# A change to a kernel

A Trainium2 kernel in Tile. Each change is traced through the code before it is run; then its result is given, and at the end why.

## The inputs

From the reference program:

~~~python
D_MODEL = 1024
BATCH = 1
SEQ = 256
DEPTH = 2
N_EVEN = (DEPTH + 1) // 2
N_ODD = DEPTH // 2
EPS = 1e-6
GDN_HEADS = D_MODEL // 256
GDN_DK = 128
GDN_DV = 128
GDN_CONV = 4
GDN_CHUNK = 64
SB_HEADS = D_MODEL // 128
SB_DH = 64
SB_BLOCK = 128
RET_HEADS = D_MODEL // 256
RET_DK = 256
RET_DV = 512
RET_CHUNK = 128
ROPE_BASE = 10000.0
FFN_HIDDEN = ((8 * D_MODEL // 3 + 255) // 256) * 256
GDN_QK = GDN_HEADS * GDN_DK
GDN_VW = GDN_HEADS * GDN_DV
SB_W = SB_HEADS * SB_DH
HYB_SPLITS = (GDN_QK, GDN_QK, GDN_VW, GDN_VW, GDN_HEADS, GDN_HEADS, SB_W, SB_W, SB_W)
HYB_IN = sum(HYB_SPLITS)
CONV_CH = 2 * GDN_QK + GDN_VW
MIX_W = GDN_VW + SB_W
RET_QK = RET_HEADS * RET_DK
RET_VW = RET_HEADS * RET_DV
RET_SPLITS = (RET_QK, RET_QK, RET_VW, RET_VW)
RET_IN = sum(RET_SPLITS)
MIX_WIDTH = D_MODEL
LRU_WIDTH = MIX_WIDTH // 2
LRU_BLOCKS = 8
LRU_BLOCK_DIM = LRU_WIDTH // LRU_BLOCKS
CONV_WIDTH = 4
LRU_C = 8.0
N_HEADS = 8
HEAD_DIM = (MIX_WIDTH - LRU_WIDTH) // N_HEADS
def setup_inputs(seed=0):
    out = dict(first_inputs(seed))
    for name, value in second_inputs(seed + 1).items():
        if name != "x":
            out[name + "_2"] = value
    return out
def setup_inputs(seed=0):
    import zlib
    import numpy as np
    out = dict(_drawn_inputs(seed))
    spreads = {}
    factors = {'sb_q_norm': 4.908,
     'sb_k_norm': 5.047,
     'lru_ba_2': 24.877,
     'lru_bx_2': 8.0,
     'cmp_pos_k_2': 33.556,
     'cmpk_b1_2': 50.342,
     'cmpk_b2_2': 64.0,
     'cmp_pos_v_2': 4.536,
     'cmpv_b1_2': 6.725,
     'cmpv_b2_2': 4.46,
     'gn_lru_g_2': 5.456,
     'gn_nsa_g_2': 5.116}
    for name, (base, spread) in spreads.items():
        noise = np.random.default_rng([zlib.crc32(name.encode()), seed]).standard_normal(out[name].shape)
        drawn = base * np.exp(spread * noise) if base else spread * noise
        out[name] = __import__('jax').numpy.asarray(drawn.astype(out[name].dtype))
    for name, factor in factors.items():
        out[name] = (out[name] * factor).astype(out[name].dtype)
    return out
~~~

## The kernel

This version passes the check below. Parts that the changes do not touch are left out, as marked.

~~~python
import numpy as np
import contextlib
import concourse.bass as bass
import concourse.tile as tile
from concourse import mybir
D, T, HID, NE = 1024, 256, 2816, 22
PAR = []
for _l in range(2):
    PAR += [(f"ada_b{_l}", 48), (f"nm{_l}", 8), (f"nf{_l}", 8)]
PAR += [("hconv", 48), ("sbq", 1), ("sbk", 1)]
for _l in range(2):
    PAR += [(f"bin{_l}", 16), (f"cw{_l}", 16), (f"cb{_l}", 4), (f"ba{_l}", 4), (f"bx{_l}", 4),
# ... lines 13 to 41 left out
def constants():
# ... lines 43 to 56 left out
    G = {}
# ... lines 58 to 70 left out
    R = {}
# ... lines 72 to 85 left out
    N = {}
# ... lines 87 to 102 left out
def _const_arrays():
    arrs, at = {}, {}
# ... lines 105 to 110 left out
        at[name] = o
    return arrs, at
def pack(I):
    I = {k: np.asarray(v) for k, v in I.items()}
    A, _ = _const_arrays()
# ... lines 116 to 124 left out
    order = []
# ... lines 126 to 138 left out
    fm, tm, gt, wo, bd, cw1 = [], [], [], [], [], []
# ... lines 140 to 148 left out
    for l in range(2):
# ... lines 150 to 178 left out
        par[f"posk{l}"] = np.concatenate([I["cmp_pos_k_2"][l].T] * 2)
        par[f"posv{l}"] = np.concatenate([I["cmp_pos_v_2"][l].T] * 2)
# ... lines 181 to 187 left out
    A["sec_fm"], A["sec_tm"], A["sec_g"] = np.stack(fm), np.stack(tm), np.stack(gt)
    A["sec_out"], A["sec_bd"], A["cmp_w1"] = np.stack(wo), np.stack(bd), np.stack(cw1)
    A["par"] = np.concatenate([par[n] for n, _ in PAR], axis=1)
    A["row"] = np.concatenate([row[n] for n, _ in ROW])[None]
    A["lnrow"] = np.stack([np.stack([I[n][l] for n in ("ln1_g_2", "ln1_b_2", "ln2_g_2", "ln2_b_2")]) for l in range(2)])
# ... lines 193 to 199 stand in the diff
U32 = mybir.dt.uint32
BF16 = mybir.dt.bfloat16
F16 = mybir.dt.float16
AF = mybir.ActivationFunctionType
ALU = mybir.AluOpType
PSUM = bass.MemoryType.PSUM
# ... lines 206 to 211 stand in the diff
        for o in others:
            next(o, None)
    for o in others:
        for _ in o:
            pass
def twice(steps):
    for _ in steps:
        next(steps, None)
        yield
class Body:
    def __init__(self, tc, I, out, stages=ALL_STAGES):
        self.tc, self.nc, self.I, self.out, self.stages = tc, tc.nc, I, out, stages
        self.at = _const_arrays()[1]
# ... lines 225 to 230 left out
    def con(self, name, t=None, table="k_base"):
        o, w = self.at[table][name]
        return (self.BASE if t is None else t)[:, o:o + w]
    def load_const(self, pool, table, after=None):
# ... lines 235 to 238 left out
    def load(self, t, a, after=None):
        if after is None:
            self.nc.scalar.dma_start(t, a)
        else:
            with self.tc.issue_after(after.ins):
# ... lines 244 to 251 stand in the diff
        hi = self.HL.tile([128, 1024], F32R, name="whi", tag="whi")
        lo = self.HL.tile([128, 1024], F32R, name="wlo", tag="wlo")
        with self.behind("act"):
            self.last_hi = self.nc.scalar.activation(hi[:, :n], src, AF.Copy)
        with self.behind("dve"):
            self.last_split = self.nc.vector.tensor_sub(lo[:, :n], src, hi[:, :n].bitcast(F32))
        return hi, lo
    def behind(self, engine):
        n, ins = self.fence[engine]
        self.fence[engine] = (n - 1, ins)
        return self.tc.issue_after(ins) if 0 <= n < self.FENCED else contextlib.nullcontext()
    def units(self, ap, n):
        for i in range(0, n, 2):
            t = self.load2(ap[i:i + 2])
            for j in range(2):
                yield self.split(t[:, j, :])
    def fm_product(self, out, unit):
        nc = self.nc
        whi, wlo = unit
        for k in range(8):
            a, b = whi[:, k * 128:(k + 1) * 128], wlo[:, k * 128:(k + 1) * 128]
            nc.tensor.matmul(out, a, self.hhi[:, k, :], start=(k == 0), stop=False)
            nc.tensor.matmul(out, a, self.hlo[:, k, :], start=False, stop=False)
            nc.tensor.matmul(out, b, self.hhi[:, k, :], start=False, stop=(k == 7))
    def tm_product(self, outs, unit, j, kc, cols, nunits):
        nc = self.nc
        whi, wlo = unit
# ... lines 279 to 288 left out
    def narrow(self, W, w, n):
        nc = self.nc
        hi = W.tile([128, 8 * n], F32R, name="nhi", bufs=1)
        lo = W.tile([128, 8 * n], F32R, name="nlo", bufs=1)
# ... lines 293 to 304 left out
        for ti in range(2):
            nc.tensor.transpose(out[:, ti, :], t[:, ti * 128:(ti + 1) * 128], self.ident[0:n, 0:n])
        yield out
    def out_product(self, outs, unit, ahi, alo, first, last, tis=(0, 1), halves=(0, 1)):
        nc = self.nc
        whi, wlo = unit
        for ti in tis:
            xh, xl = ahi[:, ti * 128:(ti + 1) * 128], alo[:, ti * 128:(ti + 1) * 128]
            for half in halves:
                s = slice(half * 512, half * 512 + 512)
                nc.tensor.matmul(outs[ti][half], xh, whi[:, s], start=first, stop=False)
                nc.tensor.matmul(outs[ti][half], xh, wlo[:, s], start=False, stop=False)
            for half in halves:
                s = slice(half * 512, half * 512 + 512)
                nc.tensor.matmul(outs[ti][half], xl, whi[:, s], start=False, stop=last)
    def out_tail(self, acc, tail):
        for ti in range(2):
            for half in range(2):
                for i, (unit, ahi, alo) in enumerate(tail):
                    self.out_product(acc, unit, ahi, alo, False, i == len(tail) - 1, tis=(ti,), halves=(half,))
    def acc4(self):
        return [[self.ps([128, 512], "a") for _ in range(2)] for _ in range(2)]
    def rsqrt(self, pool, src, n, scale, eps, name):
        nc = self.nc
        r = pool.tile([128, n], F32, name=name)
        nc.vector.tensor_scalar(r, src, scale, eps, op0=ALU.mult, op1=ALU.add)
        nc.gpsimd.tensor_tensor(r, r, self.con("mhalf")[:, 0:1].to_broadcast([128, n]), op=ALU.pow)
        return r
    def rsqrt2(self, pool, halves, eps, name):
        nc = self.nc
        r = pool.tile([128, 1], F32, name=name)
# ... lines 336 to 342 stand in the diff
            if k % 8 == 0:
                p4 = {i: self.ps([128, 2, 2, 128]) for i in range(k, min(k + 8, nk), 2)}
                for ti in range(2):
                    for i, p in p4.items():
                        for q in range(2):
                            if diag is None:
                                nc.tensor.transpose(p[:, q, ti, :], src(ti, i + q), self.ident)
                            else:
                                nc.tensor.matmul(p[:, q, ti, :], src(ti, i + q), diag[ti], start=True, stop=True)
            pv = p4[k].rearrange("p a b c -> p a (b c)")
            d = slice(first + k, first + k + 2)
            if scale is None:
# ... lines 355 to 361 stand in the diff
                                               scale=scale[:, c:c + 1])
                dve = nc.vector.tensor_copy(hi[:, d, :], f)
                nc.vector.tensor_sub(lo[:, d, :], f, hi[:, d, :].bitcast(F32))
# ... lines 365 to 382 stand in the diff
        self.rms = []
        for ti in range(2):
            ss = P.tile([128, 2], F32, name="nss", tag="nss")
            for half in range(2):
                s = slice(half * 512, half * 512 + 512)
                x = self.X[:, ti, s]
                t = P.tile([128, 512], F32, name="gres", tag="gres")
                if acc is not None:
                    nc.vector.tensor_mul(t, acc[ti][half], gt[:, s])
                    nc.vector.tensor_add(x, x, t)
                if norm:
                    nc.scalar.activation(t, x, AF.Square, scale=1.0 / 32, accum_out=ss[:, half:half + 1])
# ... lines 395 to 399 left out
    def mod_norm(self, gain, sc, sh):
# ... lines 401 to 407 left out
        self.to_fm(lambda ti, k: self.X[:, ti, k * 128:(k + 1) * 128], 8, self.hhi, self.hlo, scale=g, bias=sh,
                   diag=self.rms)
        self.rms = []
    def ada_steps(self, l, groups, paired=False, pool=None):
        nc = self.nc
        mod = self.mod.setdefault(l, {})
        for i in groups:
            mod[i] = self.MOD.tile([128, 8], F32, name=f"mod{l}_{i}")
        order = [(i, c) for c in range(0, 8, 2) for i in groups] if paired else [(i, c) for i in groups for c in range(0, 8, 2)]
        for i, c in order:
            m, j = mod[i], i * 8 + c
            t2 = self.load2(self.I["ada"][l, j:j + 2]) if pool is None else None
            for q in range(2):
# ... lines 421 to 425 left out
                nc.vector.scalar_tensor_tensor(t, t, 1.0, self.crow, op0=ALU.mult, op1=ALU.mult,
                                               accum_out=m[:, c + q:c + q + 1])
# ... lines 428 to 431 left out
        t = self.GT.tile([128, 1024], F32, name="gt", tag="gt")
        for half in range(2):
# ... lines 434 to 440 left out
    def out_all(self, acc, ap, hi, lo, n, first=0):
        U = {}
        order = [(first + i) % n for i in range(n)]
# ... lines 444 to 452 left out
        self.out_tail(acc, [(U[c], hi[c], lo[c]) for c in order[-2:]])
    def hyb(self):
        nc, tc, I = self.nc, self.tc, self.I
        m = self.mod[0]
        self.mod_norm(self.par("nm0"), m[1], m[0])
        with tc.tile_pool(name="hy", bufs=1) as P, tc.tile_pool(name="hw", bufs=2) as W:
# ... lines 459 to 471 left out
            def conv(p, ch, dst):
# ... lines 473 to 476 left out
                acc = W.tile([128, 256], F32, name="cacc")
# ... lines 478 to 483 left out
            def squares(ss, src, cols, n):
                s = W.tile([128, 256], F32, name="sqr")
                nc.scalar.activation(s, src, AF.Square)
                def sums():
# ... lines 488 to 519 left out
            def others():
# ... lines 521 to 583 left out
            gt = self.gate_row(0, 2)
            self.new_m()
            mhi, mlo = self.mhi, self.mlo
            self.gdn_out(P, O[0], norms[0], vb0[0], sg, mhi, mlo)
            acc = self.acc4()
            hi = [mhi[:, c, :] for c in range(4)] + [shi[:, c, :] for c in range(4)]
            lo = [mlo[:, c, :] for c in range(4)] + [slo[:, c, :] for c in range(4)]
# ... lines 591 to 598 left out
        nc.scalar.activation(ax, ax, AF.Exp, scale=-1.0)
# ... lines 600 to 605 left out
        nc.scalar.activation(ax, ax, AF.Ln, bias=self.con("one"))
# ... lines 607 to 632 left out
        tri, ident = self.con("tri"), self.ident
# ... lines 634 to 641 left out
        D, LT, AT, X, XT, vb = [], [], [], [], [], []
# ... lines 643 to 746 left out
        pv = self.ps([128, 4, 128], "a")
# ... lines 748 to 834 left out
        nc, I = self.nc, self.I
        m = self.mod[l]
        self.mod_norm(self.par(f"nf{l}"), m[4], m[3])
        with self.tc.tile_pool(name="ff", bufs=2) as W:
# ... lines 839 to 842 left out
    def ffn_loop(self, l, extra, W):
        nc, I = self.nc, self.I
        gt = None
        acc = self.acc4()
        raw_out, prev = None, None
        tail = []
        for j in range(23):
            if j < 22:
# ... lines 851 to 856 left out
                a = W.tile([128, 256], F32, name="fa")
                nc.scalar.activation(a, p[:, 0, :], AF.Silu)
                nc.vector.tensor_mul(a, a, p[:, 1, :])
                ahi = W.tile([128, 256], F32R, name="fah", bufs=3)
                alo = W.tile([128, 256], F32R, name="fal", bufs=3)
# ... lines 862 to 864 left out
            if prev is not None:
                i, ro, ahi, alo = prev
# ... lines 867 to 873 left out
        for _ in extra:
            pass
        gt = self.gate_row(l, 5)
        self.out_tail(acc, tail)
        self.x_norm(acc, gt, norm=(l == 0))
    def ret(self, ada=()):
        nc, tc, I = self.nc, self.tc, self.I
        m = self.mod[1]
        self.mod_norm(self.par("nm1"), m[1], m[0])
        with tc.tile_pool(name="re", bufs=1) as P, tc.tile_pool(name="rw", bufs=2) as W:
# ... lines 884 to 916 left out
            for h in range(4):
# ... lines 918 to 920 left out
                v = W.tile([128, 2, 512], F32, name="rv")
# ... lines 922 to 930 left out
                for ti in range(2):
                    next(extra, None)
                    d = W.tile([128, 512], F32, name="rdump", tag="rsil")
                    nc.vector.scalar_tensor_tensor(d, o[:, ti, h, :], 1.0, o[:, ti, h, :], op0=ALU.mult, op1=ALU.mult,
                                                   accum_out=ss[:, ti, h:h + 1])
# ... lines 936 to 950 left out
            gt = self.gate_row(1, 2)
            acc = self.acc4()
            self.out_all(acc, I["ret_out"], [ohi[:, c, :] for c in range(16)], [olo[:, c, :] for c in range(16)], 16)
            self.x_norm(acc, gt)
    def mix(self, l):
        nc, tc, I = self.nc, self.tc, self.I
        self.x_to_h()
        par = lambda n: self.par(f"{n}{l}")
        with tc.tile_pool(name="mx", bufs=1) as P, tc.tile_pool(name="mw", bufs=2) as W:
# ... lines 960 to 962 left out
            bias = par("bin")
# ... lines 964 to 969 left out
            gw = P.tile([128, 192], F32, name="sgw")
# ... lines 971 to 1023 left out
            for part in (0, 1):
# ... lines 1025 to 1035 left out
                acc = [[self.ps([128, 512]) for _ in range(2)] for _ in range(2)]
                c0 = 4 * part
                self.out_all(acc, I["sec_out"][l, c0:c0 + 4], [yhi[:, c0 + c, :] for c in range(4)],
                             [ylo[:, c0 + c, :] for c in range(4)], 4)
                for ti in range(2):
                    for half in range(2):
                        s = slice(half * 512, half * 512 + 512)
                        rc = r[:, ti:ti + 1]
                        if part == 0:
                            nc.vector.tensor_scalar(z[:, ti, s], self.X[:, ti, s], ALPHA, None, op0=ALU.mult)
                            nc.vector.scalar_tensor_tensor(z[:, ti, s], acc[ti][half], rc, z[:, ti, s],
                                                           op0=ALU.mult, op1=ALU.add)
                        else:
                            nc.vector.scalar_tensor_tensor(z[:, ti, s], acc[ti][half], rc, z[:, ti, s],
                                                           op0=ALU.mult, op1=ALU.add,
                                                           accum_out=zs[:, ti, half:half + 1])
                            self.layer_norm(z, zs, l, 0, ti, half)
# ... lines 1053 to 1059 stand in the diff
        stats = self.ln_stats(z, zs, ti, half, zn)
        if half == 0:
            return
        mean, r = stats
        nc.vector.tensor_scalar(zn[:, ti, :], z[:, ti, :], mean, None, op0=ALU.add)
        d = P.tile([128, 128], F32, name="nrd", tag=f"nrd{ti}", bufs=1)
        nc.vector.tensor_scalar(d, self.ident, r[:, 0:1], None, op0=ALU.mult)
        diag.append(d)
        rs.append(r)
    def ln_stats(self, z, zs, ti, half, dump):
        nc, P = self.nc, self.WK
        s = slice(half * 512, half * 512 + 512)
# ... lines 1072 to 1076 left out
        nc.scalar.activation(dump[:, ti, s], z[:, ti, s], AF.Square, bias=m[:, 0:1], scale=1.0 / 32,
                             accum_out=var[:, half:half + 1])
        if half == 0:
            return
        nc.vector.tensor_scalar(m[:, 1:2], zs[:, ti, 0:1], zs[:, ti, 1:2], -1.0 / 1024, op0=ALU.add, op1=ALU.mult)
        nc.vector.tensor_sub(m[:, 2:3], zs[:, ti, 0:1], zs[:, ti, 1:2])
        nc.vector.tensor_scalar(m[:, 2:3], m[:, 2:3], m[:, 2:3], -1.0 / 1048576, op0=ALU.mult, op1=ALU.mult)
        r = P.tile([128, 1], F32, name="lnr", tag="lnr")
        nc.vector.tensor_scalar(m[:, 2:3], m[:, 2:3], 1e-5, None, op0=ALU.add)
        nc.vector.tensor_scalar(r, var[:, 0:1], var[:, 1:2], m[:, 2:3], op0=ALU.add, op1=ALU.add)
# ... lines 1087 to 1093 stand in the diff
        return G
    def finish(self, z, zs, l, which, ti, half):
        nc = self.nc
        if ti == half == 0:
            self.last_rows, self.stats = self.ln_rows(l, which), []
        stats = self.ln_stats(z, zs, ti, half, self.X)
        if half == 1:
            self.stats.append(stats)
# ... lines 1102 to 1108 stand in the diff
                nc.vector.scalar_tensor_tensor(y[:, ti, s], z[:, ti, s], mean, G[:, 0, s], op0=ALU.add, op1=ALU.mult)
        for ti, (mean, r) in enumerate(self.stats):
            for s in halves:
                nc.vector.scalar_tensor_tensor(y[:, ti, s], y[:, ti, s], r, G[:, 1, s], op0=ALU.mult, op1=ALU.add)
                nc.sync.dma_start(self.out[0, ti * 128:ti * 128 + 128, s], y[:, ti, s])
    def settle(self):
        if self.pending is None:
            return
        nc = self.nc
        z, rs = self.pending[0], self.pending[4]
        l, which = self.pend_rows
        G = self.ln_rows(l, which)
        with self.tc.issue_after(self.last_split.ins):
            for ti in range(2):
                nc.vector.scalar_tensor_tensor(self.X[:, ti, :], z[:, ti, :], rs[ti], G[:, 0, :], op0=ALU.mult, op1=ALU.mult)
                nc.vector.tensor_add(self.X[:, ti, :], self.X[:, ti, :], G[:, 1, :])
        self.pending = None
# ... lines 1126 to 1173 left out
        nc.scalar.activation(ab, ab, AF.Exp, scale=-1.0)
        nc.scalar.activation(ab, ab, AF.Ln, bias=self.con("one"))
# ... lines 1176 to 1215 left out
        nc.scalar.activation(th, th, AF.Sqrt, scale=0.25)
# ... lines 1217 to 1233 left out
    def nsa(self, P, W, q, kbd, vs, kcb, vcb, gts, distr, slope, yf):
# ... lines 1235 to 1252 left out
        for ti in range(2):
# ... lines 1254 to 1256 left out
        def weights(c, ti):
            nk, d0 = 128 * (ti + 1), 128 * ti
# ... lines 1259 to 1262 left out
            for b in range(2):
# ... lines 1264 to 1267 left out
                for g in range(2):
                    nc.scalar.activation(s[:, g, b, 0:nk], p[:, g, 0:nk], AF.Exp, bias=mx[:, b, g:g + 1],
                                         accum_out=sm[:, g, b:b + 1])
# ... lines 1271 to 1298 left out
        for c in range(4):
            for ti in range(2):
                cur = weights(c, ti)
                if c == 0 and ti == 0:
                    for half in range(2):
                        pt = self.ps([64, 4, 128], "a")
                        for i in range(4):
                            j = 4 * half + i
                            nc.tensor.transpose(pt[:, i, :], sc[:, 2 * j:2 * j + 2, :].rearrange("p a b -> p (a b)"), self.ident)
                        nc.scalar.activation(cT[:, 4 * half:4 * half + 4, :], pt, AF.Copy)
                if prev is not None:
                    values(*prev)
                if ti == 0:
                    po = self.ps([128, 256], "a")
                prev = (c, ti, po, cur)
                yield
        values(*prev)
# ... lines 1316 to 1351 stand in the diff
                    with tc.issue_after(self.last_hi.ins):
# ... lines 1353 to 1400 stand in the diff
                        s = slice(half * 512, half * 512 + 512)
                        nc.vector.scalar_tensor_tensor(z[:, ti, s], self.X[:, ti, s], ALPHA, acc[ti][half],
                                                       op0=ALU.mult, op1=ALU.add, accum_out=zs[:, ti, half:half + 1])
                        (self.finish if l else self.layer_norm)(z, zs, l, 1, ti, half)
    def scores(self, l, P, W):
        nc, I = self.nc, self.I
        sk = W.tile([128, 256], F32, name="subk", bufs=1)
        nc.sync.dma_start(sk, I["subk"][l])
        U = self.units(I["wq"][l], 16)
        best = [(P.tile([128, 8, 2, 16], F32, name=f"tm{ti}"), P.tile([128, 8, 2, 16], U32, name=f"tix{ti}"))
                for ti in range(2)]
        def keys(i, qt):
            p2 = self.ps([128, 2, 128], "a")
            for ti in range(2):
# ... lines 1415 to 1424 stand in the diff
            self.fm_product(p, next(U))
            qt = W.tile([128, 256], F32, name="pq")
            nc.scalar.activation(qt, p, AF.Copy)
# ... lines 1428 to 1439 stand in the diff
        nc.vector.max(m[:, 0:8], src)
        nc.vector.max_index(ix[:, 0:8], m[:, 0:8], src)
        nc.vector.match_replace(t[:, :n], m[:, 0:8], src, -3.0e38)
        nc.vector.max(m[:, 8:16], t[:, :n])
        nc.vector.max_index(ix[:, 8:16], m[:, 8:16], t[:, :n])
    def topk(self, P, W, best, ti, pace):
        nc = self.nc
        m, ix = best[ti]
# ... lines 1448 to 1450 left out
        for at, i, ni, nj in ((0, 0, 1, 16), (16, 1, 7, 8), (72, 8, 8, 1)):
            d = cand[:, :, at:at + ni * nj].rearrange("p h (i j) -> p h i j", j=nj)
            nc.vector.tensor_tensor(d, m[:, :, 0, i:i + ni, None].to_broadcast([128, 8, ni, nj]),
                                    m[:, :, 1, None, 0:nj].to_broadcast([128, 8, ni, nj]), op=ALU.add)
# ... lines 1455 to 1461 left out
        fi, fs = (W.tile([128, 128], F32, name=n, bufs=1) for n in ("tfi", "tfs"))
# ... lines 1463 to 1467 left out
        nc.vector.tensor_scalar(fs, fi, 8.0, 8.0, op0=ALU.mult, op1=ALU.add)
        nc.vector.scalar_tensor_tensor(fs, fi, 16.0, fs, op0=ALU.mult, op1=ALU.min)
        nc.vector.scalar_tensor_tensor(fs, fi, 64.0, fs, op0=ALU.add, op1=ALU.min)
        nc.vector.tensor_tensor(fb[:, 1].rearrange("p a b -> p (a b)"), cif, fs, op=ALU.subtract)
        out = W.tile([128, 3, 128], F32, name="tout", bufs=1)
        for z in range(2):
# ... lines 1474 to 1478 left out
            nc.vector.tensor_tensor(out[:, z, :], eq[:, 0].rearrange("p a b -> p (a b)"),
                                    eq[:, 1].rearrange("p a b -> p (a b)"), op=ALU.add)
            pace(self.DEC)
        e = out[:, 2, :].rearrange("p (k h) -> p k h", h=8)
        nc.vector.tensor_tensor(e, cv, cv[:, 0:1, :].to_broadcast([128, 16, 8]), op=ALU.subtract)
        nc.scalar.activation(e, e, AF.Exp)
        sm = W.tile([128, 8], F32, name="tsm")
        nc.vector.tensor_reduce(sm, e.rearrange("p k h -> p h k"), axis=mybir.AxisListType.X, op=ALU.add)
# ... lines 1487 to 1505 stand in the diff
            nc.vector.tensor_tensor(AB, iota4[:, None].to_broadcast([128, 2, 128, 4]),
                                    hk[:, 0:2, None, t].to_broadcast([128, 2, 128, 4]), op=ALU.is_equal)
            nc.vector.tensor_tensor(B2, AB[:, 1, None].to_broadcast([128, 2, 128, 4]),
                                    hk[:, 2:4, None, t].to_broadcast([128, 2, 128, 4]), op=ALU.mult)
            if late is not None:
                late()
            pace(self.QUAD)
            def late(AB=AB, B2=B2, quad=quad):
                if quad % 4 == 0:
                    self.gst = W.tile([128, 128, 16], F32, name="gst")
                p = self.ps([128, 4, 128], "a")
                for j in range(4):
                    for i in range(2):
                        nc.tensor.matmul(p[:, j, :], AB[:, 0, :, j], B2[:, i, :, j], start=(i == 0), stop=(i == 1))
                q = quad % 4 * 4
                nc.scalar.activation(self.gst[:, :, q:q + 4].rearrange("p b t -> p t b"), p, AF.Copy,
                                     scale=1.0 / GATE_UNIT)
# ... lines 1523 to 1546 stand in the diff
            self.X = CP.tile([128, 2, 1024], F32, name="X")
            self.PAR = CP.tile([128, NPAR], F32, name="par")
            self.BASE = CP.tile([128, I["k_base"].shape[1]], F32, name="k_base")
            self.ident = self.con("ident")
            self.ROW = CP.tile([128, NROW], F32, name="row")
# ... lines 1552 to 1558 stand in the diff
                    nc.scalar.activation(self.crow, self.crow, AF.Silu)
                    nc.scalar.dma_start(self.PAR, I["par"])
                    self.mod = {}
                    first = self.ada_steps(0, (1, 0) if "hyb" in S else range(6), paired="hyb" in S)
                    next(first)
                    next(first)
                    at = self.last_load
                    self.load(self.X, I["x"].rearrange("(a p) d -> p a d", p=128), at)
                    self.load(self.BASE, I["k_base"], at)
                    if "hyb" in S:
                        self.x_norm()
                    for _ in first:
                        pass
                    if "hyb" in S:
# ... lines 1573 to 1578 left out
                    if "ret" in S or "ffn1" in S:
                        if "ffn0" not in S:
                            for _ in self.ada_steps(1, (1, 0, 2)):
                                pass
                    if "mix0" in S:
                        for l in range(2):
                            self.lru_columns(l)
                    if "ret" in S:
                        self.ret([(1, (4, 3, 5))])
                    elif "ffn1" in S:
                        for _ in self.ada_steps(1, (4, 3, 5)):
                            pass
                    if "ffn1" in S:
                        self.ffn(1)
            else:
# ... lines 1594 to 1604 stand in the diff
            if "peer1" not in S:
                for ti in range(2):
                    nc.sync.dma_start(self.out[0, ti * 128:ti * 128 + 128, :], self.X[:, ti, :])
    def start_loads(self):
        nc, I = self.nc, self.I
        nc.scalar.dma_start(self.BASE, I["k_base"])
        nc.scalar.dma_start(self.X, I["x"].rearrange("(a p) d -> p a d", p=128))
# ... lines 1612 to 1618 left out
    I = {k[3:-5]: nc.dram_tensor(k, v.shape, mybir.dt.from_np(v.dtype), kind="ExternalInput").ap()
         for k, v in arrays.items()}
# ... lines 1621 to 1625 left out
~~~

## The check

Each version is built for the chip and then run in the instruction-level simulator with its race detector on. The run must end, and the outputs must be finite and agree with the reference within bounds. A version can fail by a data race, a semaphore race, a deadlock, NaN or inf, wrong values, a read of memory that it has not written, or a refusal by the build. The simulator fills memory that was never written with NaN and refuses most reads of bytes that still belong to an earlier tile. Tile gives a tile its slot at its first write; tiles of one tag take their slots in the order in which the code first writes them, while other ready work may be reordered; a deadlock over slots is found when the kernel is built.

## Change 1, to the kernel above

~~~diff
--- before.py
+++ after.py
@@ -193,7 +193,8 @@
     A["wq"] = np.stack([fm_units(I["peer_wq_2"][l]) for l in range(2)])
     A["subk"] = I["peer_subkeys_2"].transpose(0, 3, 1, 2).reshape(2, 128, 256)
     A["pu"] = I["peer_u_2"].reshape(2, 128, 128, 8, 128).transpose(0, 2, 4, 3, 1).reshape(2, 128, 128, 1024)
-    A["pv"] = I["peer_v_2"].reshape(2, 128, 64, 2048).transpose(0, 2, 1, 3)
+    for n, k in (("pv", "peer_v_2"), ("pur", "peer_u_2")):
+        A[n] = I[k].reshape(2, 128, 128, 1024).transpose(0, 2, 1, 3).reshape(32768, 1024)
     return {k: np.ascontiguousarray(v) for k, v in A.items()}
 F32 = mybir.dt.float32
 F32R = mybir.dt.float32r
@@ -206,6 +207,7 @@
 DRAM = bass.MemoryType.DRAM
 ALPHA = 4.0 ** 0.25
 GATE_UNIT = 2.0 ** 15
+RAWS, BIGS = 3, 2
 ALL_STAGES = ("hyb", "ffn0", "ret", "ffn1", "mix0", "peer0", "mix1", "peer1")
 def weave(main, *others):
     for _ in main:
@@ -244,8 +246,8 @@
                 self.nc.sync.dma_start(t, a)
     def ps(self, shape, tag="r", dt=F32):
         return (self.PA if tag == "a" else self.PR).tile(shape, dt, name="ps_" + tag, tag=tag)
-    def load2(self, ap):
-        t = self.RAW.tile([128, 2, 1024], F32, name="raw", tag="raw")
+    def load2(self, ap, pool=None):
+        t = (pool or self.RAW).tile([128, 2, 1024], F32, name="raw", tag="raw")
         self.last_load = self.nc.sync.dma_start(t, ap.rearrange("u p f -> p u f"))
         return t
     def split(self, src, n=1024, pool=None, tag="w"):
@@ -336,7 +338,7 @@
         nc.vector.tensor_scalar(r, halves[:, 0:1], halves[:, 1:2], eps, op0=ALU.add, op1=ALU.add)
         nc.gpsimd.tensor_tensor(r, r, self.con("mhalf"), op=ALU.pow)
         return r
-    def to_fm(self, src, nk, hi, lo, scale=None, bias=None, first=0, diag=None, fence=True):
+    def to_fm(self, src, nk, hi, lo, scale=None, bias=None, first=0, diag=None, fence=True, full=None):
         nc = self.nc
         p4 = {}
         for k in range(0, nk, 2):
@@ -355,7 +357,7 @@
                 act = nc.scalar.activation(hi[:, d, :], pv, AF.Copy)
                 dve = nc.vector.tensor_sub(lo[:, d, :], pv, hi[:, d, :].bitcast(F32))
             else:
-                f = self.WK.tile([128, 2, 256], F32, name="fmf", tag="fmf")
+                f = self.WK.tile([128, 2, 256], F32, name="fmf", tag="fmf") if full is None else full[:, d, :]
                 for q in range(2):
                     c = k + q
                     act = nc.scalar.activation(f[:, q, :], pv[:, q, :], AF.Identity, bias=bias[:, c:c + 1],
@@ -365,18 +367,19 @@
             if fence and k == self.FENCE:
                 self.fence = {"act": (self.FENCED, act.ins), "dve": (self.FENCED, dve.ins)}
     def new_m(self):
-        self.mhi = self.HT.tile([128, 8, 256], F32R, name="mhi", tag="hhi")
-        self.mlo = self.HT.tile([128, 8, 256], F32R, name="mlo", tag="hlo")
+        m = self.HT.tile([128, 2, 8, 256], F32R, name="mm", tag="hh")
+        self.mhi, self.mlo = m[:, 0], m[:, 1]
     def new_h(self):
-        self.hhi = self.HT.tile([128, 8, 256], F32R, name="hhi", tag="hhi")
-        self.hlo = self.HT.tile([128, 8, 256], F32R, name="hlo", tag="hlo")
-    def x_to_h(self):
+        self.hh = self.HT.tile([128, 2, 8, 256], F32R, name="hh", tag="hh")
+        self.hhi, self.hlo = self.hh[:, 0], self.hh[:, 1]
+    def x_to_h(self, full=None):
         self.new_h()
         if self.pending is None:
             self.to_fm(lambda ti, k: self.X[:, ti, k * 128:(k + 1) * 128], 8, self.hhi, self.hlo)
         else:
             z, g, b, diag, _ = self.pending
-            self.to_fm(lambda ti, k: z[:, ti, k * 128:(k + 1) * 128], 8, self.hhi, self.hlo, scale=g, bias=b, diag=diag)
+            self.to_fm(lambda ti, k: z[:, ti, k * 128:(k + 1) * 128], 8, self.hhi, self.hlo, scale=g, bias=b, diag=diag,
+                       full=full)
     def x_norm(self, acc=None, gt=None, norm=True):
         nc = self.nc
         P = self.WK
@@ -1053,7 +1056,7 @@
     def layer_norm(self, z, zs, l, which, ti, half):
         nc, P = self.nc, self.WK
         if ti == half == 0:
-            zn = self.ZN.tile([128, 2, 1024], F32, name="zn", tag="zn")
+            zn = self.BIG.tile([128, 2, 1024], F32, name="zn", tag="big")
             self.pending = (zn, self.par(f"l{which + 1}g{l}"), self.par(f"l{which + 1}b{l}"), [], [])
             self.pend_rows = (l, which)
         zn, _, _, diag, rs = self.pending
@@ -1087,7 +1090,7 @@
         nc.gpsimd.tensor_tensor(r, r, self.con("mhalf"), op=ALU.pow)
         return m[:, 1:2], r
     def ln_rows(self, l, which):
-        G = self.LN.tile([128, 2, 1024], F32, name="lngb", tag="lngb")
+        G = self.BIG.tile([128, 2, 1024], F32, name="lngb", tag="big")
         for i in range(2):
             self.load(G[:, i, :], self.I["lnrow"][l, 2 * which + i:2 * which + i + 1, :].to_broadcast([128, 1024]),
                       self.last_load)
@@ -1102,7 +1105,7 @@
         if not ti == half == 1:
             return
         G = self.last_rows
-        y = self.ZN.tile([128, 2, 1024], F32, name="zn", tag="zn")
+        y = self.BIG.tile([128, 2, 1024], F32, name="zn", tag="big")
         halves = [slice(half * 512, half * 512 + 512) for half in range(2)]
         for ti, (mean, r) in enumerate(self.stats):
             for s in halves:
@@ -1316,36 +1319,90 @@
         yield
     def peer(self, l):
         nc, tc, I = self.nc, self.tc, self.I
-        AHEAD, GB = self.AHEAD, 8
+        N, AHEAD, GB = self.DENSE, self.AHEAD, 8
+        SP, NB = T - N, N // 16
         with tc.tile_pool(name="pg", bufs=1, space=DRAM) as DG, tc.tile_pool(name="pz", bufs=1) as Z, \
-                tc.tile_pool(name="ps", bufs=2) as S, tc.tile_pool(name="pa", bufs=AHEAD + 1) as A:
-            G = DG.tile([16, 128, 2048], F32, name="G")
-            SP = DG.tile([128, 128, 256], F32, name="SP")
-            hk = Z.tile([128, 4, 256], F16, name="hk")
-            self.x_to_h()
+                tc.tile_pool(name="pu", bufs=2) as RU, tc.tile_pool(name="pf", bufs=5) as R, tc.tile_pool(name="pa", bufs=AHEAD + 1) as A:
+            G = DG.tile([NB, 128, 2048], F32, name="G")
+            hk = Z.tile([128, 4, N], F16, name="hk")
+            hf = Z.tile([128, 8, 256], F32, name="hf")
+            self.x_to_h(hf)
             acts, ru = {}, {}
-            def u_phase(b, spill=False):
+            def u_load(b):
                 if b % 2 == 0:
-                    ru[0] = self.load2(I["pu"][l, b:b + 2])
-                w = ru[0][:, b % 2, :]
-                p = self.ps([128, 256])
-                self.fm_product(p, self.split(w))
-                a = S.tile([128, 16, 16], F32, name="spact") if spill else A.tile([128, 16, 16], F32, name="pact")
-                nc.scalar.activation(a.rearrange("p a b -> p (a b)"), p, AF.Gelu_apprx_tanh)
-                if not spill:
-                    acts[b] = a
-                else:
-                    nc.scalar.dma_start(SP[b], a.rearrange("p a b -> p (a b)"))
+                    ru[0] = self.load2(I["pu"][l, b:b + 2], RU)
+                return ru[0][:, b % 2, :]
+            def u_whole(b):
+                w = u_load(b)
+                p = self.ps([128, N])
+                for k in range(8):
+                    nc.tensor.matmul(p, w[:, k * 128:(k + 1) * 128], hf[:, k, 0:N], start=(k == 0), stop=(k == 7))
+                acts[b] = A.tile([128, NB, 16], F32, name="pact")
+                nc.scalar.activation(acts[b].rearrange("p a b -> p (a b)"), p, AF.Gelu_apprx_tanh)
+            def u_split(b):
+                whi, wlo = self.split(u_load(b))
+                p = self.ps([128, 2, N])
+                for k in range(8):
+                    s = slice(k * 128, (k + 1) * 128)
+                    nc.tensor.matmul(p, whi[:, s], self.hh[:, :, k, 0:N], start=(k == 0), stop=False, skip_group_check=True)
+                    nc.tensor.matmul(p[:, 0, :], wlo[:, s], self.hhi[:, k, 0:N], start=False, stop=(k == 7),
+                                     skip_group_check=True)
+                a = acts[b] = A.tile([128, NB, 16], F32, name="pact")
+                af = a.rearrange("p a b -> p (a b)")
+                nc.scalar.activation(af, p[:, 0, :], AF.Copy)
+                nc.vector.tensor_add(af, af, p[:, 1, :])
+                nc.scalar.activation(af, af, AF.Gelu_apprx_tanh)
+            few = Z.tile([128, SP], U32, name="fidx")
+            fg = Z.tile([128, SP], F32, name="fgate")
+            fx = Z.tile([128, 1024], F32, name="fx", tag="fx")
+            fs = Z.tile([128, SP], F32, name="fs")
+            pair = Z.tile([128, SP], F32, name="fpair")
+            nc.vector.tensor_add(pair, self.ident[:, 0:SP], self.ident[:, SP:2 * SP])
+            sums = {}
+            def few_tokens():
+                order = [(z, j) for z in range(2) for j in range(SP)]
+                def fetch(i):
+                    z, j = order[i]
+                    r = R.tile([128, 1024], F32, name="frow")
+                    nc.gpsimd.indirect_dma_start(out=r, out_offset=None, in_=I["pv" if z else "pur"],
+                                                 in_offset=bass.IndirectOffsetOnAxis(few[:, j:j + 1], 0),
+                                                 element_offset=l * 16384 * 1024)
+                    return r
+                wait = [fetch(i) for i in range(4)]
+                for i, (z, j) in enumerate(order):
+                    r = wait.pop(0)
+                    if z == 0:
+                        nc.vector.scalar_tensor_tensor(r, r, 1.0, fx, op0=ALU.mult, op1=ALU.mult, accum_out=fs[:, j:j + 1])
+                        if j % 16 == 15:
+                            s = fs[:, j - 15:j + 1]
+                            nc.scalar.activation(s, s, AF.Gelu_apprx_tanh)
+                            nc.vector.tensor_mul(s, s, fg[:, j - 15:j + 1])
+                    elif j == 0:
+                        fa = sums[0] = Z.tile([128, 1024], F32, name="fa", tag="fx")
+                        nc.vector.tensor_scalar(fa, r, fs[:, 0:1], None, op0=ALU.mult)
+                    else:
+                        nc.vector.scalar_tensor_tensor(fa, r, fs[:, j:j + 1], fa, op0=ALU.mult, op1=ALU.add)
+                    if i + 4 < len(order):
+                        wait.append(fetch(i + 4))
+                    yield
+            others = few_tokens()
+            due = [0, 0.0]
+            def pace(spare):
+                due[1] += spare
+                while due[1] > 0 and due[0] < AHEAD:
+                    due[1] -= self.UNIT
+                    u_whole(due[0])
+                    due[0] += 1
             with tc.tile_pool(name="pt", bufs=1) as P:
-                due = [self.FIRST, 0.0]
-                def pace(spare):
-                    due[1] += spare
-                    while due[1] > 0 and due[0] < self.MOST:
-                        due[1] -= self.UNIT
-                        u_phase(due[0], due[0] >= AHEAD)
-                        due[0] += 1
-                with tc.tile_pool(name="psw", bufs=2) as W:
-                    best = self.scores(l, P, W)
+                with tc.tile_pool(name="hlw", bufs=2) as self.HL, tc.tile_pool(name="psw", bufs=2) as W:
+                    best, rest = self.scores(l, P, W)
+                    self.settle()
+                    for s in (0, SP):
+                        nc.scalar.activation(fx[s:s + SP, :], self.X[SP:2 * SP, 1, :], AF.Copy)
+                    pace(self.FIRST * self.UNIT)
+                    for r in rest:
+                        self.top16(W, *r, 128)
+                        pace(self.RANK)
                 with tc.tile_pool(name="ptw", bufs=2) as W:
                     self.ranks = P.tile([128, 16, 16, 8], BF16, name="ranks")
                     iota4 = P.tile([128, 128, 4], F16, name="iota4")
@@ -1353,48 +1410,67 @@
                         nc.scalar.activation(self.ranks.rearrange("p i a b -> p i (a b)"),
                                              self.con("iota")[:, 0:16, None].to_broadcast([128, 16, 128]), AF.Copy)
                         nc.scalar.activation(iota4, self.con("iota")[:, :, None].to_broadcast([128, 128, 4]), AF.Copy)
-                    for b in range(self.FIRST):
-                        u_phase(b)
-                    for ti in range(2):
-                        self.turn(W, self.topk(P, W, best, ti, pace), hk, ti)
-                        self.gbuild(W, iota4, hk, G, ti, pace)
-                made = max(due[0] + self.REST, AHEAD)
-                made += made % 2
-                for b in range(due[0], made):
-                    u_phase(b, b >= AHEAD)
-            with tc.tile_pool(name="pm", bufs=2) as W:
-                acc = self.acc4()
-                gt, rv, tail = None, None, []
+                    out = self.topk(P, W, best, 1, pace)
+                    t = slice(SP, 2 * SP)
+                    for z, at in enumerate((0, SP)):
+                        c = slice(z * SP, z * SP + SP)
+                        nc.vector.scalar_tensor_tensor(few[at:at + SP, :], out[t, 1, c], 128.0, out[t, 0, c],
+                                                       op0=ALU.mult, op1=ALU.add)
+                        nc.scalar.activation(fg[at:at + SP, :], out[t, 2, c], AF.Copy)
+                    self.turn(W, out, hk, 1, N - 128)
+                    out = self.topk(P, W, best, 0, pace)
+                    self.turn(W, out, hk, 0, 128)
+                with tc.tile_pool(name="gw", bufs=2) as W:
+                    early = [0]
+                    def both(spare):
+                        pace(spare)
+                        early[0] += 1
+                        if early[0] % 4 == 0 and early[0] <= 4 * self.EARLY:
+                            next(others)
+                            pace(1.2)
+                    self.gbuild(W, iota4, hk, G, range(N // 4), both)
+                    for b in range(due[0], AHEAD):
+                        u_whole(b)
+            with tc.tile_pool(name="hlu", bufs=3) as self.HL, tc.tile_pool(name="pm", bufs=2) as W:
+                acc = [self.ps([128, 2, N], "a") for _ in range(4)]
+                gt, rv = None, None
                 for b in range(128):
-                    if b == 72:
-                        self.settle()
-                    n = b + AHEAD - self.LAG
-                    if AHEAD <= n < made:
-                        acts[n] = A.tile([128, 16, 16], F32, name="pact")
-                        nc.sync.dma_start(acts[n].rearrange("p a b -> p (a b)"), SP[n])
-                    elif made <= n < 128:
-                        u_phase(n)
+                    n = b + AHEAD
+                    if n < 128:
+                        u_split(n)
                     if b % 2 == 0:
-                        rv = self.RAW.tile([128, 2, 1024], F32, name="raw", tag="raw")
-                        nc.sync.dma_start(rv.rearrange("p u f -> p (u f)"), I["pv"][l, b // 2])
+                        rv = self.load2(I["pv"].rearrange("(x a) f -> x a f", a=128)[l * 128 + b:l * 128 + b + 2])
                     if b % GB == 0:
-                        gt = W.tile([128, 16, GB, 16], F32, name="gtile")
+                        gt = W.tile([128, NB, GB, 16], F32, name="gtile")
                         nc.sync.dma_start(gt.rearrange("p a b c -> p a (b c)"),
                                           G[:, :, b * 16:(b + GB) * 16].rearrange("a p f -> p a f"))
                     a = acts.pop(b)
                     nc.vector.tensor_mul(a, a, gt[:, :, b % GB, :])
-                    af = a.rearrange("p a b -> p (a b)")
-                    ahi = W.tile([128, 256], F32R, name="pah")
-                    alo = W.tile([128, 256], F32R, name="pal")
-                    nc.scalar.activation(ahi, af, AF.Copy)
-                    nc.vector.tensor_sub(alo, af, ahi.bitcast(F32))
-                    unit = self.split(rv[:, b % 2, :])
-                    if b < 126:
-                        self.out_product(acc, unit, ahi, alo, b == 0, False)
+                    for c in range(8):
+                        nc.tensor.matmul(acc[c // 2][:, c % 2, :], rv[:, b % 2, c * 128:(c + 1) * 128],
+                                         a.rearrange("p a b -> p (a b)"), start=(b == 0 and c % 2 == 0), stop=(b == 127),
+                                         skip_group_check=True)
+                    next(others, None)
+                for _ in others:
+                    pass
+                back = self.BIG.tile([128, 8, N], F32, name="pback", tag="big")
+                for i in range(4):
+                    d = back[:, 2 * i:2 * i + 2, :]
+                    if i % 2:
+                        nc.vector.tensor_copy(d, acc[i])
                     else:
-                        tail.append((unit, ahi, alo))
-                self.out_tail(acc, tail)
-                z = W.tile([128, 2, 1024], F32, name="pz_", bufs=1)
+                        nc.scalar.activation(d, acc[i], AF.Copy)
+                acc = self.acc4()
+                for half in range(2):
+                    s = slice(half * 512, half * 512 + 512)
+                    for c in range(4):
+                        nc.tensor.transpose(acc[0][half][:, c * 128:(c + 1) * 128], back[:, 4 * half + c, 0:128], self.ident)
+                for half in range(2):
+                    s = slice(half * 512, half * 512 + 512)
+                    nc.tensor.matmul(acc[1][half][SP:2 * SP, :], pair, sums[0][:, s], start=True, stop=True)
+                    for c in range(4):
+                        nc.tensor.transpose(acc[1][half][0:SP, c * 128:(c + 1) * 128], back[:, 4 * half + c, 128:N], self.ident)
+                z = self.BIG.tile([128, 2, 1024], F32, name="pz_", tag="big")
                 zs = W.tile([128, 2, 2], F32, name="pzs", bufs=1)
                 for ti in range(2):
                     for half in range(2):
@@ -1415,10 +1491,10 @@
                 nc.tensor.matmul(p2[:, ti, :], qt[:, ti * 128:(ti + 1) * 128], sk[:, (i % 2) * 128:(i % 2) * 128 + 128],
                                  start=True, stop=True)
             for ti in range(2):
-                s = W.tile([128, 128], F32, name="psc", bufs=8)
+                s = W.tile([128, 128], F32, name=f"psc{ti}", bufs=8)
                 nc.scalar.activation(s, p2[:, ti, :], AF.Copy)
-                ranked.append((s, *(a[:, i // 2, i % 2, :] for a in best[ti])))
-        ranked = []
+                ranked[ti].append((s, *(a[:, i // 2, i % 2, :] for a in best[ti])))
+        ranked = [[], []]
         late = None
         for i in range(16):
             p = self.ps([128, 256])
@@ -1428,12 +1504,13 @@
             if late is not None:
                 keys(*late)
             late = (i, qt)
-            while len(ranked) > 4:
-                self.top16(W, *ranked.pop(0), 128)
+            for ti, most in ((1, 2), (0, 6)):
+                while len(ranked[ti]) > most:
+                    self.top16(W, *ranked[ti].pop(0), 128)
         keys(*late)
-        for r in ranked:
+        for r in ranked[1]:
             self.top16(W, *r, 128)
-        return best
+        return best, ranked[0]
     def top16(self, W, src, m, ix, n):
         nc = self.nc
         t = W.tile([128, 128], F32, name="tk")
@@ -1487,19 +1564,19 @@
         nc.vector.reciprocal(sm, sm)
         nc.vector.tensor_mul(e, e, sm[:, None, :].to_broadcast([128, 16, 8]))
         return out
-    def turn(self, W, out, hk, ti):
+    def turn(self, W, out, hk, ti, n):
         nc = self.nc
         p = self.ps([128, 3, 128], "a")
         for z in range(3):
             nc.tensor.transpose(p[:, z, :], out[:, z, :], self.ident)
-        t = slice(ti * 128, ti * 128 + 128)
-        nc.scalar.activation(hk[:, 0:2, t], p[:, 0:2, :], AF.Copy)
-        nc.scalar.activation(hk[:, 2, t], p[:, 2, :], AF.Copy, scale=GATE_UNIT)
-        nc.vector.scalar_tensor_tensor(hk[:, 3, t], p[:, 2, :], GATE_UNIT, hk[:, 2, t], op0=ALU.mult, op1=ALU.subtract)
-    def gbuild(self, W, iota4, hk, G, ti, pace):
+        t = slice(ti * 128, ti * 128 + n)
+        nc.scalar.activation(hk[:, 0:2, t], p[:, 0:2, 0:n], AF.Copy)
+        nc.scalar.activation(hk[:, 2, t], p[:, 2, 0:n], AF.Copy, scale=GATE_UNIT)
+        nc.vector.scalar_tensor_tensor(hk[:, 3, t], p[:, 2, 0:n], GATE_UNIT, hk[:, 2, t], op0=ALU.mult, op1=ALU.subtract)
+    def gbuild(self, W, iota4, hk, G, quads, pace):
         nc = self.nc
         late = None
-        for quad in range(32 * ti, 32 * ti + 32):
+        for quad in quads:
             t = slice(quad * 4, quad * 4 + 4)
             AB = W.tile([128, 2, 128, 4], F16, name="gAB")
             B2 = W.tile([128, 2, 128, 4], F16, name="gB2")
@@ -1523,24 +1600,23 @@
                 if quad % 4 == 3:
                     nc.scalar.dma_start(G[quad // 4], self.gst.rearrange("p b t -> p (b t)"))
         late()
-    FIRST = 8
     FENCE = 2
     FENCED = 1
-    AHEAD = 52
-    MOST = 90
-    UNIT = 1.3
-    TOP = 0.9
-    DEC = 8.0
-    QUAD = 0.85
-    REST = 6
-    LAG = 3
+    DENSE = 192
+    FIRST = 6
+    AHEAD = 48
+    UNIT = 2.6
+    RANK = 1.4
+    TOP = 1.2
+    DEC = 5.0
+    QUAD = 0.6
+    EARLY = 12
     def run(self):
         nc, tc, I = self.nc, self.tc, self.I
         S = self.stages
         self.pending, self.rms = None, []
         self.fence = {"act": (-1, None), "dve": (-1, None)}
         with tc.tile_pool(name="cp", bufs=1) as CP, \
-                tc.tile_pool(name="raw", bufs=3) as self.RAW, tc.tile_pool(name="hl", bufs=3) as self.HL, \
                 tc.tile_pool(name="ht", bufs=1) as self.HT, \
                 tc.tile_pool(name="pa_", bufs=4, space=PSUM) as self.PA, \
                 tc.tile_pool(name="pr_", bufs=4, space=PSUM) as self.PR:
@@ -1552,7 +1628,8 @@
             self.S4 = CP.tile([128, 2, 2, 4], F32, name="s4")
             first = [n for n in S if n in ("hyb", "ffn0", "ret", "ffn1")]
             if first:
-                with tc.tile_pool(name="mod", bufs=1) as self.MOD, tc.tile_pool(name="gtp", bufs=1) as self.GT, \
+                with tc.tile_pool(name="raw", bufs=3) as self.RAW, tc.tile_pool(name="hl", bufs=3) as self.HL, \
+                        tc.tile_pool(name="mod", bufs=1) as self.MOD, tc.tile_pool(name="gtp", bufs=1) as self.GT, \
                         tc.tile_pool(name="wk", bufs=2) as self.WK:
                     self.crow = self.MOD.tile([128, 1024], F32, name="crow")
                     nc.sync.dma_start(self.crow, I["c"].to_broadcast([128, 1024]))
@@ -1594,11 +1671,12 @@
                 self.start_loads()
                 for l in range(2):
                     self.lru_columns(l)
-            with tc.tile_pool(name="wk2", bufs=2) as self.WK, tc.tile_pool(name="zn", bufs=1) as self.ZN, \
-                    tc.tile_pool(name="lnp", bufs=1) as self.LN:
+            with tc.tile_pool(name="raw2", bufs=RAWS) as self.RAW, tc.tile_pool(name="wk2", bufs=2) as self.WK, \
+                    tc.tile_pool(name="big", bufs=BIGS) as self.BIG:
                 for l in range(2):
                     if f"mix{l}" in S:
-                        self.mix(l)
+                        with tc.tile_pool(name="hl", bufs=3) as self.HL:
+                            self.mix(l)
                     if f"peer{l}" in S:
                         self.peer(l)
                 self.settle()
~~~

### Trace

1. The diff in order, what each hunk alters.
 - pack: `pv` and a new `pur` become [32768, 1024] row tables.
 - New constants `RAWS, BIGS = 3, 2`.
 - `load2` takes a pool.
 - `to_fm` gets `full`, a whole fp32 destination in place of `fmf`.
 - `new_m`/`new_h`: one tile of tag "hh" in HT (bufs=1) replaces tags "hhi" and "hlo".
 - `layer_norm`: `zn` moves from ZN to BIG, tag "big".
 - `ln_rows`: `G` moves from LN to BIG, tag "big".
 - `finish`: `y` moves from ZN to BIG, tag "big".
 - `peer`: 192 dense tokens, 64 tokens by gathered rows (`few`, `fg`, `fx`, `fs`), transposed accumulation into four "a" banks, `pback` and `pz_` in BIG tag "big".
 - `scores` keeps two queues; `turn` takes n; `gbuild` takes a range of quads.
 - `run`: RAW, HL, BIG pools are rescoped; BIG has `bufs=BIGS`.

2. Row tables. `reshape(2,128,128,1024).transpose(0,2,1,3)` puts source row a*128+x at x*128+a within a layer. The index is `out[t,1,c]*128 + out[t,0,c]`, at most 127*128+127 = 16383, and `element_offset=l*16384*1024` selects the layer. Layer 1 ends at row 32767, inside 32768 rows. The dense read is `I["pv"]` rows l*128+b, a block with a on partitions, which fits the same order.

3. `hh` tile. Shape [128,2,8,256] at 4 bytes is 16 KiB, the same as two 8 KiB tiles. `self.hhi` and `self.hlo` are views of it. One release now covers both halves, so `mm` waits for readers of both; the old form waited for each separately, and `gdn_out` fills both halves after `new_m`. Nothing printed reads `hhi` after `new_m` has begun writing.

4. `hf`. `to_fm` with 8 columns of k writes `full[:, d, :]` for d = 0:2, 2:4, 4:6, 6:8, so all 8 rows by 256 columns are written before `u_whole` reads `hf[:, k, 0:N]`. The branch needs `scale` not None, which holds when `pending` is set; each peer follows a mix whose layer norm sets it. In the else branch q indexes `f[:, q, :]` of a two-row view, which fits.

5. PSUM. `u_split`: p is [128,2,192], 1536 bytes, one bank. The k=0 `whi` matmul writes all 384 columns with start=True, then `wlo` adds to the first 192. `acc[c//2][:, c%2, :]`: c even starts the bank at b=0; c odd has start=False, and its columns' bits were just cleared, so it overwrites. This is the idiom of the Trainium skill's PSUM page, first_mm only on the first matmul in the bank with disjoint columns. Four "a" tiles are held by `acc`; `few_tokens` uses no PSUM, so no bank is wanted during the loop.

6. Gather ring. R has 5 slots; `wait` starts with 4. Trip 0 pops row 0, reads it, then fetches row 4. Trip 127 (z=1, j=63) fetches none. At most 4 are waiting and one is in use. `fx` and `fa` share a one-slot tag: `fa` is first written at i=64, after the 64 readers of `fx`. 12 early steps and 116 in the loop total 128, so `sums[0]` exists before `pair` is multiplied by it. `pair` sums partitions m and m+64, which hold the two halves of the chosen experts for one token.

7. Partition fill. `few` and `fg` are written at 0:64 and 64:128, `fx` at both from `X[64:128, 1]`, so each is whole before use. `fs` is written column by column by `accum_out`, then 16 at a time through Gelu, before the z=1 reads. `settle` writes X before the copies into `fx`. Order is by Tile's dependencies.

8. Tag "big", first half of a layer. BIG has two slots of [128,2,1024] (8 KiB). At mix 0, `layer_norm` takes `zn`. In peer 0, `x_to_h` reads it, then `settle` takes G as the second tile, reads `zn` and G, and sets pending to None. Both are then free. The question is whether the later tiles of the tag fit in the two slots.

9. End of peer 0. `pback` (6 KiB, padded to the slot) takes slot 0. The transposes read it into `acc`. `pz_` takes slot 1. `layer_norm(z, zs, 0, 1, 0, 0)` then asks for `zn`, written first by `ln_stats` as `dump[:, ti, s]`. `pback`'s readers, the transposes, do not depend on `zn`, so slot 0 comes free. Live: `pz_` and `zn`, two tiles in two slots. Fits.

10. Mix 1 and the start of peer 1. A settled or pending `zn` plus one G makes two; `pz_` of layer 0 had its last read in the layer norm. The code between is partly left out (where mix settles, where its own z lives), so nothing is claimed there. Peer 1 repeats step 8.

11. End of peer 1, where `(self.finish if l else self.layer_norm)` calls `finish`. `pback` in slot 0, `pz_` in slot 1. At ti = half = 0, `self.ln_rows(l, which)` makes G of tag "big"; its first write is the load, and it takes slot 0 once the transposes are done. `ln_stats` dumps into `self.X`, needing no slot. At ti = half = 1: `y = self.BIG.tile([128, 2, 1024], F32, name="zn", tag="big")`. Its first write is `scalar_tensor_tensor(y[:, ti, s], z[:, ti, s], mean, G[:, 0, s], ...)`. That instruction reads z, which is `pz_`, and G.

12. Can either slot be free then? `pz_` is read by all four first-loop instructions, the earliest of which is y's own first write. G is read by them through `G[:, 0, s]` and by the second loop through `G[:, 1, s]`, which itself reads y. A release depends on all accessors of a tile. So y's slot waits on a release that waits on instructions which write y. Three tiles are live together and `BIGS` is 2.

13. Does another line widen it? `bufs=BIGS` with `RAWS, BIGS = 3, 2` is the only setting, and neither the `G`, `y` nor `pz_` call passes its own `bufs`. In the old code `pz_` was in W with bufs=1, G in the LN pool and y in ZN, three separate places, so the cycle is new.

14. Other checks. `acc[1][half][SP:2*SP, :]` with `pair` [128,64] writes partitions 64 to 127 and the transposes write 0 to 63: different quadrants of one bank, so one's start does not clear the other's bits. The SBUF total cannot be formed from the printed lines.

15. Forecast: the slot cycle of step 12 does not depend on schedule; every order meets it at the last peer's `finish`, and slot deadlocks are found when the kernel is built, ahead of any value. Steps 2 to 7 leave no competing fault. A deadlock is expected.

Verdict before the run: it deadlocks (chance of passing: 3 in 100).

### Result

The version deadlocked.

~~~text
DeadlockException: Deadlock detected!
Tile zn_23722 (needed by I-23723, InstTensorScalarPtr from kernel.py::1112) is waiting for a slot of tag 'big' of pool 'big' (bufs=2); all of that tag's slots are held by lngb_23692, pz__23689.
If the tiles on a line above must be live at the same time, raise bufs= for their tag or give some of them another tag.
  line 1700, in kernel: with tile.TileContext(nc) as tc:
~~~

## Trying a fix

Step 12 found it: `zn_23722` is `y` in `finish`, and I-23723 at line 1112 is its first write. It reads `lngb_23692` (`G`) and `pz__23689` (`z`), which hold both slots of `big`. Each block of `z` is last read there, so `y` can use its storage.

~~~diff
--- before.py
+++ after.py
@@ -1106,5 +1106,5 @@
             return
         G = self.last_rows
-        y = self.BIG.tile([128, 2, 1024], F32, name="zn", tag="big")
+        y = z
         halves = [slice(half * 512, half * 512 + 512) for half in range(2)]
         for ti, (mean, r) in enumerate(self.stats):
~~~

With `y = z` no third tile is requested, so `pz_` and `G` fit in the two slots and no SBUF is added. Both statistics passes over `z` precede the overwrite, each first-loop instruction reads exactly the block it writes, and the output transfers follow through tracked dependencies. What remains is a fault that the deadlock hid, such as a race around the gathered rows or a numeric bound. Chance of passing: 80 in 100.

The patched version passed the check.

The run confirms that two slots of `big` suffice once the output is formed in `z`, and that the values stay within bounds; the patched version was not run on a chip. The patch cures the fault for the check. It gives up only separate storage for `y`: `pz_` stays held until the output transfers end. The message also names the remedy of raising bufs; a third slot of `big` would add 8 KiB to each partition. How much SBUF stays free is not shown.

## Why change 1 failed

A tile's slot is taken at its first write and given back only after its last accessor. An instruction that makes the first write of one tile while it reads others of the same tag therefore needs a slot for each of them at once. The first half comes from the check's statement, the second from the releases that depend on all accessors. Before the change, `W`, LN and ZN each supplied one of the three places.

On a chip. The build stops while the instructions are being ordered, so no program exists and nothing reaches a chip.

The trace in hindsight. The forecast was right, and step 11 had the order that step 12 turned into the cycle. Steps 11 to 13 and 15, on which the verdict rests, hold. Step 5's "no bank is wanted during the loop" holds for tag "a" only, since `u_split` takes a tile of tag "r" there. Step 3 rests on left-out lines for `gdn_out`, and step 10 leaves mix unjudged. The patched version keeps the gather, the PSUM groups, `hf` and the `pair` sum unchanged, so its pass closes the doubts of steps 2 to 7 and 14 for the simulator.

To carry over. When a change makes more tiles share a tag or lowers its bufs, count, at each first write, the other tiles of that tag that the writing instruction itself uses or that an instruction depending on that write still uses, and compare the count plus one with bufs.
